# A change to a kernel

A Trainium2 kernel in Tile for eight cores. Each change is traced through the code before it is run; then its result is given, and at the end why.

## The inputs

From the reference program:

~~~python
D_MODEL = 1024
BATCH = 1
SEQ = 256
DEPTH = 2
GRID_W = 64
CTX_LEN = 256
HEAD_DIM = 64
N_HEADS = D_MODEL // 128
N_KV_HEADS = N_HEADS // 4
GQA_GROUP = N_HEADS // N_KV_HEADS
ATTN_WIDTH = N_HEADS * HEAD_DIM
KV_WIDTH = N_KV_HEADS * HEAD_DIM
WINDOW = 128
BLOCK = 128
ROPE_THETA = 10000.0
HYENA_ORDER = 2
HYENA_WIDTH = D_MODEL // 4
SHORT_CONV = 3
FILTER_BANDS = 16
FILTER_EMB = 2 * FILTER_BANDS + 1
FILTER_HIDDEN = 64
DECAY_TARGET = 1e-2
FAST_DECAY_PCT = 0.3
SLOW_DECAY_PCT = 1.5
FNET_WIDTH = D_MODEL // 4
FNET_GROUPS = 4
FNET_GROUP_DIM = FNET_WIDTH // FNET_GROUPS
N_BRANCHES = 3
Q_END = ATTN_WIDTH
K_END = Q_END + KV_WIDTH
V_END = K_END + KV_WIDTH
HY_END = V_END + (HYENA_ORDER + 1) * HYENA_WIDTH
FN_END = HY_END + FNET_WIDTH
IN_WIDTH = FN_END + N_BRANCHES * D_MODEL
D_FF = 256 * ((8 * D_MODEL // 3 + 255) // 256)
N_EXPERTS = 8
TOP_K = 2
EPS = 1e-6
kernel_name = "hybrid_dit_swa_hyena_fnet_moe"
~~~

The reference program's inputs, by name, type and shape, before any split over the cores:

~~~text
x: bfloat16 [1, 256, 1024]
c: bfloat16 [1, 1024]
ctx: bfloat16 [1, 256, 1024]
c_ctx: bfloat16 [1024]
w_ada: bfloat16 [2, 1024, 6144]
b_ada: bfloat16 [2, 6144]
norm1_g: bfloat16 [2, 1024]
norm2_g: bfloat16 [2, 1024]
w_in: bfloat16 [2, 1024, 4864]
q_norm_g: bfloat16 [2, 64]
k_norm_g: bfloat16 [2, 64]
attn_sink: bfloat16 [2, 8]
hy_conv_w: bfloat16 [2, 3, 1, 768]
hy_conv_b: bfloat16 [2, 768]
hy_filt_w1: bfloat16 [2, 33, 64]
hy_filt_b1: bfloat16 [2, 64]
hy_filt_freq1: bfloat16 [2, 64]
hy_filt_w2: bfloat16 [2, 64, 64]
hy_filt_b2: bfloat16 [2, 64]
hy_filt_freq2: bfloat16 [2, 64]
hy_filt_w3: bfloat16 [2, 64, 1024]
hy_bias: bfloat16 [2, 2, 256]
w_proj_attn: bfloat16 [2, 512, 1024]
w_proj_hyena: bfloat16 [2, 256, 1024]
w_proj_fnet: bfloat16 [2, 256, 1024]
w_out: bfloat16 [2, 1024, 1024]
ffn_w_gate: bfloat16 [1, 1024, 2816]
ffn_w_up: bfloat16 [1, 1024, 2816]
ffn_w_down: bfloat16 [1, 2816, 1024]
moe_router: bfloat16 [1, 1024, 8]
moe_w_gate: bfloat16 [1, 8, 1024, 2816]
moe_w_up: bfloat16 [1, 8, 1024, 2816]
moe_w_down: bfloat16 [1, 8, 2816, 1024]
~~~

## The kernel

This version passes the check below. Parts that the changes do not touch are left out, as marked.

~~~python
import math
import numpy as np
import concourse.bass as bass
from concourse import mybir
F32, F16, BF, I32 = mybir.dt.float32, mybir.dt.float16, mybir.dt.bfloat16, mybir.dt.int32
AF = mybir.ActivationFunctionType
ALU = mybir.AluOpType
AX = mybir.AxisListType
GROUPS = [list(range(8))]
D, L, FS, EPS = 1024, 256, 352, 1e-6
FCH = [(0, 128), (128, 128), (256, 96)]
FFS = 1.0 / 16.0
CAP = 96
NX = 80
FLIGHT = 4200
TWO_PI = 2.0 * math.pi
MAGIC = 1.5 * 2.0**23
def input_shard_spec():
    w = ("core_a", "core_b", "hbm")
    return {
        "x": (None, w, None),
        "ctx": (None, w, None),
# ... lines 23 to 50 left out
    def tp(m):
        return m.reshape(2, 128, -1).transpose(1, 0, 2)
# ... lines 53 to 89 left out
def kernel(tc, ins, outs):
# ... lines 91 to 100 left out
    with es:
        sb = es.enter_context(tc.sbuf_pool(name="sb", bufs=1))
        wpool = es.enter_context(tc.sbuf_pool(name="wp", bufs=1))
        mpool = es.enter_context(tc.sbuf_pool(name="mp", bufs=1))
        ps = es.enter_context(tc.psum_pool(name="ps", bufs=8))
        ET = mybir.EngineType
        es.enter_context(tc.manual_schedule(engines={ET.PE, ET.DVE, ET.Activation, ET.SP}))
        cnt = [0]
        def T(shape, dt, name, tag=None, bufs=None):
            cnt[0] += 1
            kw = {}
            if bufs:
                kw["bufs"] = bufs
            return sb.tile(shape, dt, name=f"{name}_{cnt[0]}", tag=tag or f"{name}_{cnt[0]}", **kw)
        def P(shape, dt=F32):
            cnt[0] += 1
            return ps.tile(shape, dt, name=f"ps_{cnt[0]}", tag="ps")
        def M(shape, dt, name, offset, bufs=1):
            cnt[0] += 1
            return mpool.tile(shape, dt, name=f"{name}_{cnt[0]}", tag=f"m_{name}", offset=offset, bufs=bufs)
        def W(shape, dt, name, offset):
            return wpool.tile(shape, dt, name=name, tag=name, offset=offset)
        V, A, G, PE = nc.vector, nc.scalar, nc.gpsimd, nc.tensor
        pid = nc.sync.partition_id()
        def bc(ap, shape):
            return ap.to_broadcast(shape)
        S, X = nc.sync, nc.scalar
# ... lines 128 to 133 left out
        S.dma_start(out=xs[0:32, :], in_=ins["x"][0])
        X.dma_start(out=identf[:], in_=id_d[:, :])
        S.dma_start(out=xs[32:64, :], in_=ins["ctx"][0])
        X.dma_start(out=cond[0:8, :], in_=ins["c"][0, :].rearrange("(k p) -> k p", p=128))
        X.dma_start(out=cond[8:16, :], in_=ins["c_ctx"][:].rearrange("(k p) -> k p", p=128))
        KB = 1024
# ... lines 140 to 143 left out
        S.dma_start(out=wa0[:], in_=ada[0, :, bass.ds(pid * 256, 256)].rearrange("(k p) c -> p k c", p=128))
# ... lines 145 to 148 left out
        S.dma_start(out=z66[:], in_=z66_d[:, :])
# ... lines 150 to 171 left out
        def hold(d, on):
            tc.add_manual_dep(d.ins, on.ins.name, mybir.DependencyInfo(mybir.DependencyClass.Sync, mybir.DependencyReason.DATA), reason="paced load")
        def bulk(dst, src, n=1, after=None):
            m = dst.shape[1] // n
            for i in range(n):
# ... lines 177 to 179 left out
                for e, sz in reversed(chain):
                    room -= sz
                    if room < 0:
                        if paced[0]:
                            hold(d, e)
                        break
                if after is not None:
                    hold(d, after)
                chain.append((d, size))
        def win_tile(l, offset):
            w = W([128, 8, 736], BF, f"win{l}", offset)
            src = ins["w_in"][l].rearrange("(k p) c -> p k c", p=128)
            def mixcols(after=None):
                for g in range(3):
                    bulk(w[:, :, 256 + 32 * g:288 + 32 * g], src[:, :, bass.ds(pid * 32 + (768 + 256 * g), 32)], after=after)
            def qkcols(after=None):
                bulk(w[:, :, 0:64], src[:, :, bass.ds(pid * 64, 64)], 1, after)
                bulk(w[:, :, 64:128], src[:, :, bass.ds((pid // 4) * 64 + 512, 64)])
                bulk(w[:, :, 128:192], src[:, :, bass.ds((pid // 4) * 64 + 640, 64)])
                bulk(w[:, :, 192:256], src[:, :, bass.ds((pid // 2) * 64 + 1536, 64)])
            def gatecols(after=None):
                bulk(w[:, :, 352:736], src[:, :, bass.ds(pid * 384 + 1792, 384)], 2, after=after)
            return w, mixcols, qkcols, gatecols
        win0, mixcols0, qkcols0, gatecols0 = win_tile(0, 24 * KB)
        S.dma_start(out=cwr[:], in_=ins["hy_conv_w"].rearrange("l j o (g c) -> (l j o) g c", g=3)[:, :, bass.ds(pid * 32, 32)])
        S.dma_start(out=cbrow[96:97].rearrange("p l (g c) -> p l g c", g=3), in_=ins["hy_conv_b"].rearrange("l (g c) -> l g c", g=3)[:, :, bass.ds(pid * 32, 32)].unsqueeze(0))
# ... lines 206 to 215 left out
        def proj_tile(l, offset):
            wp = W([128, 8, 1024], BF, f"wproj{l}", offset)
            wo = W([128, 8, 1024], BF, f"wout{l}", offset + 16 * KB)
            def load(after=None, late=None):
                bulk(wp[:, 4:6, :], ins["w_proj_hyena"][l].rearrange("(p b) c -> p b c", b=2), after=after)
                bulk(wp[:, 6:8, :], ins["w_proj_fnet"][l].rearrange("(p b) c -> p b c", b=2))
                bulk(wp[:, 0:4, :], ins["w_proj_attn"][l].rearrange("(p b) c -> p b c", b=4), 2)
                bulk(wo[:, 0:4], ins["w_out"][l].rearrange("(k p) c -> p k c", p=128)[:, 0:4], 2)
                bulk(wo[:, 4:8], ins["w_out"][l].rearrange("(k p) c -> p k c", p=128)[:, 4:8], 2, late)
            return wp, wo, load
        def load_wa1(after=None):
            bulk(wa1[:], ada[0, :, bass.ds(pid * 512 + 2048, 512)].rearrange("(k p) c -> p k c", p=128), 2, after)
        def load_wa2(after=None):
            bulk(wa2[:], ada[1, :, bass.ds(pid * 768, 768)].rearrange("(k p) c -> p k c", p=128), 4, after)
        fgu = W([128, 8, 2, FS], BF, "fgu", 68 * KB)
        fdn = W([128, 3, 1024], BF, "fdn", 80 * KB)
        def load_ffn(after=None):
            for q, n in enumerate(("ffn_w_gate", "ffn_w_up")):
                bulk(fgu[:, :, q, :], ins[n][0].rearrange("(k p) f -> p k f", p=128), 2, after)
            bulk(fdn[:, 0:2, :], ins["ffn_w_down"][0, 0:256].rearrange("(k p) c -> p k c", p=128))
            bulk(fdn[0:96, 2:3, :], ins["ffn_w_down"][0:1, 256:352].rearrange("o p c -> p o c"))
        wp0, wo0, load_proj0 = proj_tile(0, 36 * KB)
        win1, mixcols1, qkcols1, gatecols1 = win_tile(1, 92 * KB)
        def first_loads(after):
            hold(S.dma_start(out=w3[:], in_=ins["hy_filt_w3"].rearrange("l h (a c) -> (l h) a c", a=4)[:, :, bass.ds(pid * 32, 32)]), after)
            S.dma_start(out=core[:], in_=core_d[bass.ds(pid, 1)].rearrange("r p h f -> (r p) h f"))
            paced[0] = True
# ... lines 243 to 268 left out
        def rsqrt(dst, var, shape, tag):
            t_ = T(shape, F32, "nw" + tag, tag="nw" + tag, bufs=2)
            V.tensor_scalar(dst.bitcast(I32), var.bitcast(I32), -0.5, 1597463007.0, ALU.mult, ALU.add)
            for _ in range(2):
                V.tensor_tensor(t_[:], dst, dst, ALU.mult)
                V.scalar_tensor_tensor(t_[:], t_[:], -0.5, var, ALU.mult, ALU.mult)
                V.scalar_tensor_tensor(dst, t_[:], 1.5, dst, ALU.add, ALU.mult)
        RSQ = AF.Abs_reciprocal_sqrt
        def table(f):
            A.activation(wt[:], epsc[:], f)
        mods = T([128, 2, 6, 8, 2], F32, "mods")
        def ada_mm(dst, w, nch):
            p_ = P([128, nch, 4])
            for j in range(nch):
                for k in range(8):
                    PE.matmul(p_[:, j, :], w[:, k, 128 * j:128 * j + 128], cmov[:, k, :], start=(k == 0), stop=(k == 7))
            V.tensor_copy(dst, p_[:, :, 0:2])
            V.tensor_tensor(dst, p_[:, :, 2:4], dst, ALU.add)
        def xch(dst, src, pattern, kind, stream=None, sizes=None):
            ds, ss_ = (dst, src) if isinstance(dst, list) else ([dst], [src])
            kw = {"stream": stream} if stream else {}
            with tc.collective(replica_groups=GROUPS, shared_outs=ds, sems=1, **kw) as cc:
                (recv,) = cc.sems
                inc = 0
                for d_, s_ in zip(ds, ss_):
                    inc += cc.remote_dma_broadcast_einops(d_, s_, remote_sem=recv, sizes=sizes, **{kind: pattern})
                cc.wait_inc(recv, inc, acquire=ds)
        modA = T([128, 2, 2], F32, "modA")
        modAr = T([128, 8, 2, 2], F32, "modAr")
        def scale_vec(l, i):
            a = T([128, 2, 8], F32, "sv")
            g = vecT[:, 16 * i + 8 * l:16 * i + 8 * l + 8]
            V.scalar_tensor_tensor(a[:], mods[:, l, 3 * i + 1].rearrange("p k c -> p c k"), 1.0, bc(g.unsqueeze(1), [128, 2, 8]), ALU.add, ALU.mult)
            return a
        def ck(ap):
            return ap.rearrange("p c k t -> p (c k) t")
        def rms(x, nC):
            sq = T([128, nC, 8, 32], BF, "sq", tag="sq")
            sp = P([128, nC, 32])
            for hv in range(2):
                A.activation(sq[:, :, 4 * hv:4 * hv + 4], x[:, 0:nC, 4 * hv:4 * hv + 4], AF.Square)
                for k in range(4 * hv, 4 * hv + 4):
                    PE.matmul(sp[:], onesb[:], sq[:, :, k], start=(k == 0), stop=(k == 7))
            rstd = T([128, nC, 32], F32, "rstd", tag="rstd")
            A.activation(rstd[:], sp[:], RSQ, scale=1.0 / D, bias=epsc[:])
            return rstd
        h_i = [None, None]
        def shift_bc(l, i, nC):
            return bc(mods[:, l, 3 * i].rearrange("p k c -> p c k")[:, 0:nC].unsqueeze(3), [128, nC, 8, 32])
# ... lines 318 to 331 left out
        def warm(n, mov=None):
            pw = P([128, 512])
            for i in range(n):
                PE.matmul(pw[:], ident16[:], spec[:, 0:512] if mov is None else mov, start=True, stop=True)
# ... lines 336 to 371 left out
        def sin_stage(p_, s):
            t_ = T([128, 256], F32, "sn_t", tag="xa")
            V.tensor_scalar(t_[:], p_[:], fv[:, s:s + 1], fv[:, 2 + s:3 + s], ALU.mult, ALU.add)
            r_ = T([128, 256], F32, "sn_r", tag="xh")
            V.tensor_scalar(r_[:], t_[:], MAGIC, MAGIC, ALU.add, ALU.subtract)
            V.tensor_tensor(t_[:], t_[:], r_[:], ALU.subtract)
            o_ = T([128, 256], F32, "sn_o", tag="y1")
            A.activation(o_[:], t_[:], AF.Sin, scale=6.283185)
            return o_
# ... lines 381 to 399 left out
        hT = hT0
# ... lines 401 to 427 left out
        def spectra():
# ... lines 429 to 440 left out
            for l in range(2):
# ... lines 442 to 447 left out
                G.tensor_scalar(kb[:, 0:2], kb[:, 2:4], -1.0, None, ALU.mult)
                KA.append(ka)
                KBt.append(kb)
        def mods_rest(l, w, nch, m0):
            mb = T([128, nch, 2], F32, "modB")
            mr = T([128, 8, nch, 2], F32, "modBr")
            ada_mm(mb[:], w, nch)
            xch(mr[:], mb[:], "R p j c -> S p R j c", "repeat", stream="mod")
            def finish():
                V.tensor_tensor(mods[:, l, m0:].rearrange("p m k c -> p (m k) c").rearrange("p (r j) c -> p r j c", j=nch), mr[:],
                                bc(bT[:, l, m0:].rearrange("p m k -> p (m k)").rearrange("p (r j) -> p r j", j=nch).unsqueeze(3), [128, 8, nch, 2]), ALU.add)
            return finish
# ... lines 460 to 465 left out
        GC, GS, QG, SNK, HB, CD = [], [], [], [], [], []
        for l in range(2):
# ... lines 468 to 471 left out
            for hf in range(2):
# ... lines 473 to 476 left out
                for h in range(2):
                    G.tensor_tensor(sv[:, :, :, h], bc(rv[:, :, h].unsqueeze(1), [128, 2, 2, 16]), gv[:, :, :, 1 - h], ALU.mult)
            GC.append(gc)
            GS.append(gs)
            QG.append(g_)
            s_ = T([128, 2], F32, "snkf")
            G.tensor_copy(s_[:, 0:1], snk[:, l:l + 1])
            G.tensor_scalar(s_[:, 1:2], s_[:, 0:1], -1.0, None, ALU.mult)
            SNK.append(s_)
            cd = T([97, 3, 96], BF, "cd")
            G.memset(cd[96:97], 0.0)
            for j in range(3):
                V.tensor_scalar(cd[0:96, j], identf[0:96, 0:96], cwf[:, 3 * l + j:3 * l + j + 1], None, ALU.mult)
            G.tensor_copy(cd[96:97, 1], cbrow[96:97, l])
            CD.append(cd)
        def mixer(l, hT, win, wp, wo, xT, nC, after_half=None):
            t = 32 * nC
            n = 256 * nC
            q1 = 0 if nC == 2 else 1
            def mov(k):
                return hT[:, 0:nC, k]
# ... lines 498 to 529 left out
            for c in range(2):
                q0 = 0 if c < nC else 1
                hi = 256 if c < nC else 192
                p_ = P([128, 2, 256])
                for hf in range(2):
                    for k in range(8):
                        PE.matmul(p_[:, hf, 64 * q0:hi], hT[:, c, k, 128 * hf:128 * hf + 128], win[:, k, 64 * q0:hi], start=(k == 0), stop=(k == 7))
                qps.append(p_[:, :, 0:128].rearrange("p h (q d) -> p h q d", q=2))
                sqq = T([128, 2, 2, 64], F32, "sqq", tag="sqq", bufs=2)
                A.activation(sqq[:, :, q0:2], qps[c][:, :, q0:2], AF.Square)
                V.tensor_reduce(ss[:, c, :, q0:2], sqq[:, :, q0:2], AX.X, ALU.add)
                A.activation(v16[:, c, :, 0:hi - 128], p_[:, :, 128:hi], AF.Copy)
                qk_norm(c, q0)
            pc = P([128, 2 * nC, 96])
# ... lines 544 to 553 left out
            gps = {}
            def gates(b, lo=0, hi=8):
                if lo == 0:
                    gps[b] = P([128, n])
                for k in range(lo, hi):
                    PE.matmul(gps[b][:], win[:, k, 352 + 128 * b:480 + 128 * b], mov(k), start=(k == 0), stop=(k == 7))
                if hi == 8:
                    A.activation(gth[:, :, b].rearrange("p s (c t) -> p s c t", c=nC), gps[b][:].rearrange("p (c s t) -> p s c t", c=nC, t=32), AF.Tanh, scale=0.5)
            def hy_forward(o, z, z16):
                tb = T([128, nC, 2, 32], F32, "tb", tag="tb")
                G.tensor_tensor(tb[:].rearrange("p c h f -> p (c h) f"), z.rearrange("p c h f -> p (c h) f"), bc(HBf[l][:, o].unsqueeze(1), [128, 2 * nC, 32]), ALU.mult)
                pz = P([128, 4, nC, 32])
                for s, off in enumerate([0, 128, 256, 384]):
                    for hf in range(2):
                        PE.matmul(pz[:, s], dft[:, hf, off:off + 128], z16[:, :, hf, :], start=(hf == 0), stop=(hf == 1))
                return tb, pz
            def hy_spectrum(o, pz):
                kav = KA[l][:, :, 32 * o:32 * o + 32]
                kbv = KBt[l][:, :, 32 * o:32 * o + 32]
                y1 = T([128, 4, nC, 32], F32, "y1", tag="y1")
                y2 = T([128, 4, nC, 32], F32, "y2", tag="y2")
                V.tensor_tensor(y1[:], pz[:], bc(kav.unsqueeze(2), [128, 4, nC, 32]), ALU.mult)
                V.tensor_tensor(y2[:, 0:2], pz[:, 2:4], bc(kbv[:, 0:2].unsqueeze(2), [128, 2, nC, 32]), ALU.mult)
                V.tensor_tensor(y2[:, 2:4], pz[:, 0:2], bc(kbv[:, 2:4].unsqueeze(2), [128, 2, nC, 32]), ALU.mult)
                y16 = T([128, 4, nC, 32], F16, "y16", tag="y16")
                V.tensor_tensor(y16[:], y1[:], y2[:], ALU.add)
                return y16
            def hy_inverse(o, y16, tb, dst):
                pi = P([128, 2, nC, 32])
                for hf in range(2):
                    for s in range(4):
                        PE.matmul(pi[:, hf], idft[:, s, 128 * hf:128 * hf + 128], y16[:, s], start=(s == 0), stop=(s == 3))
                zn = T([128, nC, 2, 32], F32, "zn", tag="zn", bufs=2)
                V.tensor_tensor(zn[:], pi[:].rearrange("p h c f -> p c h f"), tb[:], ALU.add)
                V.tensor_tensor(dst, zn[:], uc[:, :, :, 32 * o:32 * o + 32], ALU.mult)
            def scores(c):
                nk = 512 if c == 0 else 256
                sps = []
                for hf in range(2):
                    s_ = P([128, nk])
                    PE.matmul(s_[:], qT[:, c, 128 * hf:128 * hf + 128], kTf[:, 512 - nk:512], start=True, stop=(c == 1))
                    if c == 0:
                        o_ = 128 * (1 - hf)
                        PE.matmul(s_[:, o_:o_ + 128], identb[:], maskb[:, hf], start=False, stop=True)
                    sps.append(s_)
                return sps
            def softmax(c, sps):
# ... lines 601 to 613 left out
            def normalise(c, pp, sm, es_):
                nk = 512 if c == 0 else 256
                V.tensor_tensor(sm[:], sm[:], es_[:], ALU.add)
                V.reciprocal(sm[:], sm[:])
                for hf in range(2):
                    V.tensor_scalar(pp[:, hf, 0:nk], pp[:, hf, 0:nk], sm[:, hf:hf + 1], None, ALU.mult)
            def flip(c, pp):
                nkc = 4 if c == 0 else 2
                pt = P([128, 2, nkc, 128], F16)
                for hf in range(2):
                    for kc in range(nkc):
                        PE.transpose(pt[:, hf, kc], pp[:, hf, 128 * kc:128 * kc + 128], ident16[:])
                pT = M([128, 2, 4, 128], F16, "pT", 16384, bufs=2)
                V.tensor_copy(pT[:, 0, 0:nkc], pt[:, 0])
                A.activation(pT[:, 1, 0:nkc], pt[:, 1], AF.Copy)
                return pT
            oT = P([64, 2, 256])
            def weigh(c, pT):
                nkc = 4 if c == 0 else 2
                for kc in range(nkc):
                    kg = kc + 4 - nkc
                    PE.matmul(oT[:, c].rearrange("p (h q) -> p h q", h=2), v16[:, kg // 2, kg % 2, 0:64], pT[:, :, kc], start=(kc == 0), stop=(kc == nkc - 1))
# ... lines 636 to 738 left out
        def gate_vec(l, i, c_):
            gt = T([128, 2, 8], F32, "gt")
            V.tensor_scalar(gt[:], mods[:, l, 3 * i + 2].rearrange("p k c -> p c k"), c_, None, ALU.mult)
            return gt
        def resid(xT, y, gt, nC):
            xn = T([128, nC, 8, 32], F32, "xn", tag="xn", bufs=2)
            gv = gt[:, 0:nC].rearrange("p c k -> p (c k)").unsqueeze(2)
            V.tensor_tensor(ck(xn[:]), ck(y[:]), bc(gv, [128, 8 * nC, 32]), ALU.mult)
            V.tensor_tensor(xn[:], xn[:], xT[:, 0:nC], ALU.add)
            return xn
        HBf = []
        for l in range(2):
            hb = T([128, 2, 32], F32, "hbf")
            G.tensor_copy(hb[:], hbias[:, l])
            HBf.append(hb)
        def reduce_tokens(send, nC):
            rc = T([128, 8, nC, 8, 32], F16, "rc", tag="hT")
            xch(rc[:].rearrange("p r c k t -> p r (c k t)"), send[:].rearrange("p s c k t -> p s (c k t)"), "R p S f -> S p R f", "rearrange")
            p_ = P([128, nC, 8, 32])
            for r in range(8):
                PE.matmul(p_[:].rearrange("p c k t -> p (c k t)"), ident16[:], rc[:, r].rearrange("p c k t -> p (c k t)"), start=(r == 0), stop=(r == 7))
            return p_
# ... lines 761 to 780 left out
        for hv in range(2):
# ... lines 782 to 791 left out
            xch(rc.rearrange("p r c k t -> p r (c k t)"), send[:].rearrange("p s c k t -> p s (c k t)"), "R p S f -> S p R f", "rearrange", stream=f"ff{hv}")
            rcs.append(rc)
        table(RSQ)
        gt2 = gate_vec(0, 1, 1.0 / FFS)
# ... lines 796 to 805 left out
        def load_egu(e):
            w = W([128, 8, 2, FS], BF, f"egu{e}", e * 11264)
            nc.sync.dma_start(out=w[:, :, 0, :], in_=ins["moe_w_gate"][0, e].rearrange("(k p) f -> p k f", p=128))
            nc.sync.dma_start(out=w[:, :, 1, :], in_=ins["moe_w_up"][0, e].rearrange("(k p) f -> p k f", p=128))
            egu[e] = w
        wp1, wo1, load_proj1 = proj_tile(1, 24 * KB)
        load_proj1()
        gu, wd = {}, {}
        GU_OFF = [0, 8, 16, 56, 68, 76, 84, 92, 24, 32, 40]
        WD_OFF = [64, 100, 48, 52, 0, 4, 8, 12, 16, 20, 56]
        ew = [ins[n][0, 0] for n in ("moe_w_gate", "moe_w_up", "moe_w_down")]
        def load_gu(i, off, sfx="", after=None):
            w = M([128, 8, 2, 256], BF, "gux", 4224) if sfx else W([128, 8, 2, 256], BF, f"gu{i}", off)
            for q in range(2):
                (S.dma_start if sfx else bulk)(w[:, :, q], ew[q][:, 256 * i:256 * i + 256].rearrange("(k p) f -> p k f", p=128), **({} if sfx else dict(after=after)))
            return w
        def load_wd(i, off, sfx="", after=None):
            w = M([128, 2, 1024], BF, "wdx", 12416) if sfx else W([128, 2, 1024], BF, f"wd{i}", off)
            (S.dma_start if sfx else bulk)(w[:], ew[2][256 * i:256 * i + 256].rearrange("(k p) c -> p k c", p=128), **({} if sfx else dict(after=after)))
            return w
        def half_gu(i, q, after=None):
            if i not in gu:
                gu[i] = W([128, 8, 2, 256], BF, f"gu{i}", GU_OFF[i] * KB)
            bulk(gu[i][:, :, q], ew[q][:, 256 * i:256 * i + 256].rearrange("(k p) f -> p k f", p=128), after=after)
        def get_gu(i, after=None):
            gu[i] = load_gu(i, GU_OFF[i] * KB, after=after)
        def get_wd(i, after=None):
            wd[i] = load_wd(i, WD_OFF[i] * KB, after=after)
        get_gu(0, fs_i)
        a11 = scale_vec(1, 0)
        hT3 = norm_mod(x2, 1, 0, 2, a11)
        get_gu(1, h_i[0])
        get_gu(2)
        get_gu(3)
        get_wd(0)
        get_gu(4)
        get_gu(5)
        a21 = scale_vec(1, 1)
        gt3 = gate_vec(1, 1, 0.5)
        shc = T([128, 8], F16, "shc")
        V.tensor_copy(shc[:], mods[:, 1, 3, :, 0])
        psr = P([8, 128], F16)
        PE.transpose(psr[:], shc[:], ident16[:])
        shr = T([8, 128], F16, "shr")
        A.activation(shr[:], psr[:], AF.Copy)
        pcr = P([32, 8])
        for k in range(8):
            PE.matmul(pcr[:], shc[:, k:k + 1].to_broadcast([128, 32]), rtr[:, k], start=(k == 0), stop=(k == 7))
        rtc = T([32, 8], F32, "rtc")
        V.tensor_copy(rtc[:], pcr[:])
        sq3 = T([128, 8, 32], BF, "sq3", tag="sq")
        xa3 = T([128, 8, 32], F16, "xa3", tag="h")
        def start_norm(hv, x):
            r = slice(4 * hv, 4 * hv + 4)
            A.activation(sq3[:, r], x[:, 0, r], AF.Square)
            V.tensor_tensor(xa3[:, r], x[:, 0, r], bc(a21[:, 0, r].unsqueeze(2), [128, 4, 32]), ALU.mult)
        x3 = mixer(1, hT3, win1, wp1, wo1, x2, 1, start_norm)
        hm = T([32, 1024], F16, "hm", tag="th", bufs=2)
        hall = T([128, 4096], F16, "hall", tag="hT")
        actx = hall[:, 2048:3808].rearrange("p (i n) -> p i n", i=22)
        hall = hall[:, 0:2048].rearrange("p (b f) -> p b f", b=2)
        ssp, plg = P([32, 1]), P([32, 8])
        pth = []
        def rows(q):
            pth.append(P([32, 4, 128], F16))
            for k in range(4):
                PE.transpose(pth[q][:, k], xa3[:, 4 * q + k], ident16[:])
        rows(0)
        for k in range(8):
            PE.matmul(ssp[:], sq3[:, k], onesb[:, 0:1], start=(k == 0), stop=(k == 7))
        for k in range(8):
            PE.matmul(plg[:], xa3[:, k], rtr[:, k], start=(k == 0), stop=(k == 7))
        rows(1)
        V.tensor_copy(hm[:, 0:512], pth[0][:].rearrange("p k d -> p (k d)"))
        rs3 = T([32, 1], F32, "rs3")
        A.activation(rs3[:], ssp[:], RSQ, scale=1.0 / D, bias=epsc[0:32])
        hm_i = A.activation(hm[:, 512:1024], pth[1][:].rearrange("p k d -> p (k d)"), AF.Copy)
        table(AF.Tanh)
        cmb = T([32, 8, 3], F32, "cmb")
        lg = T([32, 8], F32, "lg")
        V.scalar_tensor_tensor(lg[:], plg[:], rs3[:], rtc[:], ALU.mult, ALU.add)
        m8 = T([32, 8], F32, "m8")
        V.max(m8[:], lg[:])
        V.tensor_scalar(cmb[:, :, 0], lg[:], m8[:, 1:2], None, ALU.subtract)
        cm_i = V.scalar_tensor_tensor(cmb[:, :, 1], lg[:], m8[:, 0:1], cmb[:, :, 0], ALU.subtract, ALU.add)
        G.tensor_copy(cmb[:, :, 2], rs3[:].to_broadcast([32, 8]))
        cin = T([128, 2, 3], F32, "cin")
        xch(hall[:, :, 0:512], hm[:, 0:512], "R (a b) f -> S (R a) b f", "repeat", sizes={"b": 2}, stream="ha")
        xch(cin[:], cmb[:], "R (a b) S f -> S (R a) b f", "rearrange", sizes={"b": 2}, stream="cmb")
        xch(hall[:, :, 512:1024], hm[:, 512:1024], "R (a b) f -> S (R a) b f", "repeat", sizes={"b": 2}, stream="hb")
        half_gu(7, 1, hm_i)
        flight[0] = 2 * FLIGHT
        for i in range(8, 11):
            get_gu(i)
        for i in range(1, 11):
            get_wd(i)
        ovs = M([128, 2, 1024], F16, "ovs", 16512)
        G.memset(ovs[:], 0.0)
        gtrow = T([CAP, 512], F16, "gtrow", tag="v16")
        x3r = T([64, 2, 256], F32, "x3r", tag="xT")
        def shift_rows(n):
            ph = [P([128, 4, n]) for _ in range(2)]
            for q in range(2):
                PE.matmul(ph[q][:], shr[:], bc(ident16[0:8, 4 * q:4 * q + 4].unsqueeze(2), [8, 4, n]), start=True, stop=False)
            return ph
        def gather(ph, sel, hg):
            for q in range(2):
                for k in range(4):
                    for b in range(2):
                        PE.matmul(ph[q][:, k], hall[:, b, 512 * q + 128 * k:512 * q + 128 * k + 128], sel[:, b], start=False, stop=(k == 3 and b == 1))
                if q == 0:
                    V.tensor_copy(hg[:, 0:4], ph[q][:])
                else:
                    A.activation(hg[:, 4:8], ph[q][:], AF.Copy)
        px3 = P([64, 2, 256])
        def turn_x3(lo, hi):
            for k in range(lo, hi):
                q = (k // 2) % 2
                PE.transpose(px3[32 * q:32 * q + 32, k // 4, 128 * (k % 2):128 * (k % 2) + 128], x3[:, 0, k], identf[:])
        turn_x3(0, 2)
        ph = shift_rows(CAP)
        pgt = P([CAP, 512])
        for k in range(4):
            dg = T([128, 128], F16, "dg", tag="gcd", bufs=2)
            V.tensor_scalar(dg[:], identf[:], gt3[:, 0, k:k + 1], None, ALU.mult)
            PE.matmul(pgt[:, 128 * k:128 * k + 128], ones16[:, 0:CAP], dg[:], start=True, stop=True)
        mk = T([128, 3], F16, "mk")
        V.memset(mk[:, 0:1], 0.0)
        V.tensor_scalar(mk[:, 1:3], cin[:, :, 0], 0.0, None, ALU.is_ge)
        mr = T([128, 2], F32, "mr")
        V.scalar_tensor_tensor(mr[:], cin[:, :, 0], 0.0, cin[:, :, 2], ALU.is_ge, ALU.mult)
        ppos = P([128, 4])
        PE.matmul(ppos[:, 0:2], tri16, mk[:, 1:3], start=True, stop=False)
        PE.matmul(ppos[:, 0:2], ones16[:], mk[:, 0:2], start=False, stop=True)
        PE.matmul(ppos[:, 2:4], ones16[:], mk[:, 1:3], start=True, stop=True)
        turn_x3(2, 8)
        sel = T([128, 2, CAP], F16, "sel", tag="z16")
        for b in range(2):
            V.tensor_scalar(sel[:, b], iota[:, 0:CAP], ppos[:, b:b + 1], mr[:, b:b + 1], ALU.is_equal, ALU.mult)
        hg = T([128, 8, CAP], F16, "hg", tag="xh")
        gather(ph, sel, hg)
        pos = T([128, 4], F32, "pos")
        V.tensor_copy(pos[:], ppos[:])
        cw = T([128, 2], F32, "cw")
        A.activation(cw[:], cin[:, :, 1], AF.Tanh, scale=0.5)
        V.scalar_tensor_tensor(cw[:], cw[:], 1.0, mk[:, 1:3], ALU.add, ALU.mult)
        def weighted(p, n, tag):
            w = T([128, 2, n], F16, "selw", tag=tag)
            for b in range(2):
                V.tensor_scalar(w[:, b], iota[:, 0:n], p[:, b:b + 1], cw[:, b:b + 1], ALU.is_equal, ALU.mult)
            return w
        def turn(w, n, tag):
            pst = P([n, 256], F16)
            for b in range(2):
                PE.transpose(pst[:, 128 * b:128 * b + 128], w[:, b], ident16[:])
            r = T([n, 256], F16, "swT", tag=tag)
            A.activation(r[:], pst[:], AF.Copy)
            return r
        ntok = T([128, 1], F32, "ntok")
        V.tensor_tensor(ntok[:], pos[:, 2:3], pos[:, 3:4], ALU.add)
        nti = T([128, 1], I32, "nti")
        V.tensor_copy(nti[:], ntok[:])
        selw = weighted(pos, CAP, "zo")
        act = M([128, 22, CAP], F16, "acte", 0)
        def overflow():
            for q, lo in enumerate(range(CAP, 256, NX)):
                pos2 = T([128, 2], F32, f"pos2{q}")
                V.tensor_scalar(pos2[:], pos[:, 0:2], -float(lo), None, ALU.add)
                selx = T([128, 2, NX], F16, "selx", tag="tb")
                for b in range(2):
                    V.tensor_scalar(selx[:, b], iota[:, 0:NX], pos2[:, b:b + 1], mr[:, b:b + 1], ALU.is_equal, ALU.mult)
                swx = turn(weighted(pos2, NX, "rn"), NX, "fT")
                hgx = T([128, 8, NX], F16, "hgx", tag="uc")
                gather(shift_rows(NX), selx, hgx)
                for i in range(11):
                    w = load_gu(i, None, f"x{q}")
                    pgx = P([NX, 2, 256])
                    for k in range(8):
                        PE.matmul(pgx[:], hgx[:, k], w[:, k], start=(k == 0), stop=(k == 7))
                    tx = T([NX, 256], F32, "tx", tag="y1")
                    A.activation(tx[:], pgx[:, 0], AF.Tanh, scale=0.5)
                    V.scalar_tensor_tensor(tx[:], tx[:], 1.0, pgx[:, 0], ALU.add, ALU.mult)
                    ax = T([NX, 256], F16, "ax", tag="y16")
                    V.scalar_tensor_tensor(ax[:], tx[:], 0.5 * FFS, pgx[:, 1], ALU.mult, ALU.mult)
                    pax = P([128, 2, NX], F16)
                    for j in range(2):
                        PE.transpose(pax[:, j], ax[:, 128 * j:128 * j + 128], ident16[0:NX, 0:NX])
                    V.tensor_copy(actx[:, 2 * i:2 * i + 2], pax[:])
                pyx = [P([NX, 512]) for _ in range(2)]
                for i in range(11):
                    w = load_wd(i, None, f"x{q}")
                    for j in range(2):
                        for h in range(2):
                            PE.matmul(pyx[h][:], actx[:, 2 * i + j], w[:, j, 512 * h:512 * h + 512], start=(i + j == 0), stop=(i == 10 and j == 1))
                yx = T([NX, 1024], F16, "yx", tag="zz")
                for h in range(2):
                    V.tensor_copy(yx[:, 512 * h:512 * h + 512], pyx[h][:])
                pdx = P([128, 8, NX], F16)
                for k in range(8):
                    PE.transpose(pdx[:, k], yx[:, 128 * k:128 * k + 128], ident16[0:NX, 0:NX])
                dx = T([128, 8, NX], F16, "dx", tag="ff")
                V.tensor_tensor(dx[:], pdx[:], bc(gt3[:, 0].unsqueeze(2), [128, 8, NX]), ALU.mult)
                pbx = P([NX, 1024], F16)
                for k in range(8):
                    PE.transpose(pbx[:, 128 * k:128 * k + 128], dx[:, k], ident16[:])
                yx = T([NX, 1024], F16, "yx", tag="zz")
                V.tensor_copy(yx[:], pbx[:])
                for h in range(2):
                    for b in range(2):
                        p_ = P([128, 512])
                        PE.matmul(p_[:], swx[:, 128 * b:128 * b + 128], yx[:, 512 * h:512 * h + 512], start=True, stop=True)
                        dst = ovs[:, b, 512 * h:512 * h + 512]
                        V.tensor_tensor(dst, p_[:], dst, ALU.add)
        for i in range(11):
            w = gu[i]
            pp_ = P([128, 2, 2, CAP])
            for j in range(2):
                for q in range(2):
                    for k in range(8):
                        PE.matmul(pp_[:, q, j], w[:, k, q, 128 * j:128 * j + 128], hg[:, k], start=(k == 0), stop=(k == 7))
            th = T([128, 2, CAP], F32, "the", tag="sqq", bufs=2)
            A.activation(th[:], pp_[:, 0], AF.Tanh, scale=0.5)
            V.scalar_tensor_tensor(th[:], th[:], 1.0, pp_[:, 0], ALU.add, ALU.mult)
            V.scalar_tensor_tensor(act[:, 2 * i:2 * i + 2], th[:], 0.5 * FFS, pp_[:, 1], ALU.mult, ALU.mult)
            if i == 0:
                swT = turn(selw, CAP, "uT")
                V.tensor_copy(x3r[:], px3[:])
                A.activation(gtrow[:], pgt[:], AF.Copy)
        yd = T([128, 4, CAP], F16, "yd", tag="y1")
        ye = T([CAP, 1024], F16, "ye", tag="xa")
        psx = {}
        ya = [T([CAP, 512], F16, f"ya{j}", tag=["oF", "oA"][j]) for j in range(2)]
        def down_rows(j, lo, hi):
            py0 = P([CAP, 512])
            for i in range(lo, hi):
                PE.matmul(py0[:], act[:, i], wd[i // 2][:, i % 2, 0:512], start=(i == lo), stop=(i == hi - 1))
            V.tensor_tensor(ya[j][:], py0[:], gtrow[:], ALU.mult)
        down_rows(0, 0, 16)
        cnt_reg = nc.values_load(nti[0:1, 0:1], min_val=0, max_val=256)
        with tc.If(cnt_reg > CAP):
            overflow()
        pt = P([CAP, 512], F16)
        pd = {}
        def down(dc, lo=0, hi=22):
            if lo == 0:
                pd[dc] = P([128, CAP])
            p_ = pd[dc]
            for i in range(lo, hi):
                PE.matmul(p_[:], wd[i // 2][:, i % 2, 128 * dc:128 * dc + 128], act[:, i], start=(i == 0), stop=(i == 21))
            if hi < 22:
                return
            if dc % 2:
                V.tensor_scalar(yd[:, dc - 4], p_[:], gt3[:, 0, dc:dc + 1], None, ALU.mult)
            else:
                A.activation(yd[:, dc - 4], p_[:], AF.Copy, scale=gt3[:, 0, dc:dc + 1])
        down(4, 0, 16)
        down(5, 0, 16)
        down_rows(1, 16, 22)
        V.tensor_tensor(ye[:, 0:512], ya[0][:], ya[1][:], ALU.add)
        def flip_rows(lo, hi):
            for c in range(lo, hi):
                PE.transpose(pt[:, 128 * c:128 * c + 128], yd[:, c], ident16[:])
            V.tensor_copy(ye[:, 512 + 128 * lo:512 + 128 * hi], pt[:, 128 * lo:128 * hi])
        def add_overflow(h):
            psx[h] = [P([128, 512]) for _ in range(2)]
            for b in range(2):
                PE.matmul(psx[h][b][:], ident16[:], ovs[:, b, 512 * h:512 * h + 512], start=True, stop=False)
        rc = T([128, 2, 2, 512], F16, "rc", tag="hT")
        def scatter(h):
            send = M([128, 2, 512], F16, f"send{h}", 4224 + 2048 * h)
            for b in range(2):
                PE.matmul(psx[h][b][:], swT[:, 128 * b:128 * b + 128], ye[:, 512 * h:512 * h + 512], start=False, stop=True)
            V.tensor_copy(send[:, 0], psx[h][0][:])
            A.activation(send[:, 1], psx[h][1][:], AF.Copy)
            xch(rc[:, h], send[:], "R (S a) b f -> S (R a) b f", "rearrange", sizes={"a": 16}, stream=f"s{h}")
        og = W([64, 8, 2, 256], BF, "og", 84 * KB)
        def finish(h):
            pf = P([64, 256])
            for i in range(4):
                q, b = i // 2, i % 2
                z0 = 33 - 32 * q - b
                PE.matmul(pf[:], zsel[:, z0:z0 + 64], rc[:, h, b, 256 * q:256 * q + 256], start=(i == 0), stop=(i == 3))
            ob = T([64, 256], BF, f"ob{h}", tag=["oH", "qT"][h])
            V.tensor_tensor(ob[:], pf[:], x3r[:, h], ALU.add)
            xch(og[:, :, h], ob[:], "R p f -> S p R f", "repeat", stream=f"o{h}")
        down(4, 16)
        add_overflow(0)
        down(5, 16)
        scatter(0)
        down(6)
        add_overflow(1)
        flip_rows(0, 2)
        down(7)
        flip_rows(2, 4)
        scatter(1)
        for h in range(2):
            finish(h)
        ov = out[0].rearrange("(r t) (h q f) -> h q t r f", t=32, h=2, q=2)
        for h in range(2):
            for q in range(2):
                [S, X][q].dma_start(out=ov[h, q], in_=og[32 * q:32 * q + 32, :, h])
~~~

## The check

Each version is built for the chip and then run in the instruction-level simulator with its race detector on. The run must end, and the outputs must be finite and agree with the reference within bounds. A version can fail by a data race, a semaphore race, a deadlock, NaN or inf, wrong values, a read of memory that it has not written, or a refusal by the build. The simulator fills memory that was never written with NaN and refuses most reads of bytes that still belong to an earlier tile. Tile gives a tile its slot at its first write; tiles of one tag take their slots in the order in which the code first writes them, while other ready work may be reordered; a deadlock over slots is found when the kernel is built.

## Change 1, to the kernel above

~~~diff
--- before.py
+++ after.py
@@ -1035,16 +1035,6 @@
         ye = T([CAP, 1024], F16, "ye", tag="xa")
         psx = {}
         ya = [T([CAP, 512], F16, f"ya{j}", tag=["oF", "oA"][j]) for j in range(2)]
-        def down_rows(j, lo, hi):
-            py0 = P([CAP, 512])
-            for i in range(lo, hi):
-                PE.matmul(py0[:], act[:, i], wd[i // 2][:, i % 2, 0:512], start=(i == lo), stop=(i == hi - 1))
-            V.tensor_tensor(ya[j][:], py0[:], gtrow[:], ALU.mult)
-        down_rows(0, 0, 16)
-        cnt_reg = nc.values_load(nti[0:1, 0:1], min_val=0, max_val=256)
-        with tc.If(cnt_reg > CAP):
-            overflow()
-        pt = P([CAP, 512], F16)
         pd = {}
         def down(dc, lo=0, hi=22):
             if lo == 0:
@@ -1058,10 +1048,22 @@
                 V.tensor_scalar(yd[:, dc - 4], p_[:], gt3[:, 0, dc:dc + 1], None, ALU.mult)
             else:
                 A.activation(yd[:, dc - 4], p_[:], AF.Copy, scale=gt3[:, 0, dc:dc + 1])
-        down(4, 0, 16)
-        down(5, 0, 16)
-        down_rows(1, 16, 22)
+        def down_rows(j, lo, hi):
+            py0 = P([CAP, 512])
+            for i in range(lo, hi):
+                PE.matmul(py0[:], act[:, i], wd[i // 2][:, i % 2, 0:512], start=(i == lo), stop=(i == hi - 1))
+            V.tensor_tensor(ya[j][:], py0[:], gtrow[:], ALU.mult)
+        down(4, 0, 12)
+        down(5, 0, 12)
+        down_rows(0, 0, 18)
+        cnt_reg = nc.values_load(nti[0:1, 0:1], min_val=0, max_val=256)
+        with tc.If(cnt_reg > CAP):
+            overflow()
+        down(4, 12, 20)
+        down(5, 12, 20)
+        down_rows(1, 18, 22)
         V.tensor_tensor(ye[:, 0:512], ya[0][:], ya[1][:], ALU.add)
+        pt = P([CAP, 512], F16)
         def flip_rows(lo, hi):
             for c in range(lo, hi):
                 PE.transpose(pt[:, 128 * c:128 * c + 128], yd[:, c], ident16[:])
@@ -1078,6 +1080,7 @@
             V.tensor_copy(send[:, 0], psx[h][0][:])
             A.activation(send[:, 1], psx[h][1][:], AF.Copy)
             xch(rc[:, h], send[:], "R (S a) b f -> S (R a) b f", "rearrange", sizes={"a": 16}, stream=f"s{h}")
+        ob_i = []
         og = W([64, 8, 2, 256], BF, "og", 84 * KB)
         def finish(h):
             pf = P([64, 256])
@@ -1086,11 +1089,11 @@
                 z0 = 33 - 32 * q - b
                 PE.matmul(pf[:], zsel[:, z0:z0 + 64], rc[:, h, b, 256 * q:256 * q + 256], start=(i == 0), stop=(i == 3))
             ob = T([64, 256], BF, f"ob{h}", tag=["oH", "qT"][h])
-            V.tensor_tensor(ob[:], pf[:], x3r[:, h], ALU.add)
+            ob_i.append(V.tensor_tensor(ob[:], pf[:], x3r[:, h], ALU.add))
             xch(og[:, :, h], ob[:], "R p f -> S p R f", "repeat", stream=f"o{h}")
-        down(4, 16)
+        down(4, 20)
         add_overflow(0)
-        down(5, 16)
+        down(5, 20)
         scatter(0)
         down(6)
         add_overflow(1)
@@ -1103,4 +1106,4 @@
         ov = out[0].rearrange("(r t) (h q f) -> h q t r f", t=32, h=2, q=2)
         for h in range(2):
             for q in range(2):
-                [S, X][q].dma_start(out=ov[h, q], in_=og[32 * q:32 * q + 32, :, h])
+                hold([S, X][q].dma_start(out=ov[h, q], in_=og[32 * q:32 * q + 32, :, h]), ob_i[1])
~~~

### Trace

**Step 1. The diff, hunk by hunk.**
- Hunk 1 takes `down_rows`, its first call, the `values_load`, the `tc.If` and `pt = P(...)` out of the place before `down`.
- Hunk 2 puts `down_rows` after `down`. The order becomes `down(4, 0, 12)`, `down(5, 0, 12)`, `down_rows(0, 0, 18)`, the If, `down(4, 12, 20)`, `down(5, 12, 20)`, `down_rows(1, 18, 22)`, and `pt` after the `ye` add. It touches PSUM tag `ps` (8 slots), `act`, `wd[0..10]`, `ya[0..1]`, `gtrow`.
- Hunk 3 adds the list `ob_i`.
- Hunk 4 appends the `ob` add to it, and the tails become `down(4, 20)` and `down(5, 20)`.
- Hunk 5 wraps the four output DMAs in `hold(..., ob_i[1])`.

**Step 2. Does every column sum still cover all 22 slices once?**
For dc = 4 the calls have i = 0..11, 12..19, 20..21. `start=(i == 0)` is true only at the first matmul, and `stop=(i == 21)` only at the last. `if hi < 22: return` leaves for hi = 12 and 20, so the evacuation into `yd[:, 0]` happens once, after slice 21. `if lo == 0` makes the tile once; lo = 12 and 20 fetch `pd[dc]`. dc = 5 is the same. dc = 6 and 7 run 0..21 whole.

`down_rows(0, 0, 18)` starts at 0 and stops at 17; `down_rows(1, 18, 22)` starts at 18 and stops at 21. Their sum in `ye[:, 0:512]` has every slice once, each half multiplied by `gtrow`. The start flag uses `i == lo`, so the second half is a fresh group in its own tile. The sums are whole.

**Step 3. Can another start clear the bits of an open group?**
Now pd4 and pd5 stay open while `down_rows(0)` and perhaps `overflow()` run matmuls with start=True. The Trainium skill's PSUM page says a first matmul clears the bits of its whole 2 KiB bank over its quadrants. Tiles of the PSUM pool are padded to one bank, so two live tiles do not share a bank. pd4 is alive until its evacuation after slice 21, hence no overflow tile can receive its bank. The bits of pd4 and pd5 survive the branch.

**Step 4. Are there enough PSUM slots, above all inside the branch?**
Before the expert loop ends, `px3` and `pgt` are read out at i = 0, `ppos` into `pos`, and `ph` into `hg`. First writes after the loop are pd4, pd5, py0: three slots. py0 is freed by the vector multiply into `ya[0]`, which needs only results written before the If.

Inside `overflow()` for q = 0 (lo = 96): `pst` 1, `ph` 2, then per i `pgx` and `pax`, then `pyx` 2, `pdx` 1, `pbx` 1, `p_` four in turn. Even a generous overlap of `pst`, `ph`, `pgx` and `pax` is 5; with pd4 and pd5 that is 7, and each is drained by code that follows at once. q = 1 (lo = 176) repeats it.

The branch writes far more than 8 tiles while pd4 is held. Would a strict rotation return to pd4's slot, whose release comes after the branch? Slots are taken from a free pool, not in rotation, so the held two are passed over and six remain. No slot cycle follows.

After the If: py0 of the second call makes three, freed into `ya[1]`. `add_overflow(0)` takes two, pd6 one, `add_overflow(1)` two, then `pt`, pd7 and the two `pf`. By `add_overflow(1)` pd4 and pd5 are evacuated, as both tails end before `scatter(0)`; at most psx 4, pd6, `pt`, pd7 are alive. That fits.

**Step 5. Did moving `pt` change who writes first?**
`pt` is first written in `flip_rows(0, 2)`, still after the definition and after `add_overflow(1)`. A slot comes at the first write, so the moved `tile()` call changes no order. Between the old and new place nothing names `pt`.

**Step 6. Are the SBUF operands of the earlier matmuls there before the If?**
`down(4, 0, 12)` reads `act` 0..11 from loop trips 0..5 and `wd[0..5]`. `down_rows(0, 0, 18)` reads `act` 16 and 17 from trip 8 and `wd[8]`, one tile more than before. All eleven `get_wd` calls stand above the expert loop, with wd4..wd9 at 0 to 24 KiB over gu0, gu1, gu2. Their loads wait for the loop's PE reads, which precede `down`. Could `wd[8]` at 16 KiB depend on the branch? It overlays gu2, read in trip 2, so no. The lines of `bulk` are partly left out, but its holds go to earlier items of `chain` or to `after`.

`gtrow` is written at i = 0, before `down_rows(0)`. `ya[0]` (tag `oF`) is still written before the If and `ya[1]` after; the printed tags in `overflow()` are tb, rn, fT, uc, y1, y16, zz and ff, so neither is overlaid there.

**Step 7. Tags shared with the branch.**
`yd` has tag `y1`, as does `tx` in `overflow()`. If `yd` were first written before the branch, `tx` would need its slot while `yd` waits for later reads. The parts moved ahead return at `hi < 22` and write no `yd`; the first `yd` write is in `down(4, 20)`, after the branch. `ye` (tag `xa`) is first written after `down_rows(1)`, also later. This question closes on `if hi < 22: return`.

M offsets: `gux` 4224..12416, `wdx` 12416..16512, `ovs` from 16512; `act` ends at 22·96·2 = 4224. So `act` stays intact for the rest of `down`.

**Step 8. The branch condition.**
`nti` is written by VectorE well above the expert loop; `values_load` moves only later. PE, DVE, Activation and SP follow code order, and the instructions before the If wait on nothing inside it. `ovs` is set to zero earlier and read in `add_overflow`, still after the If.

**Step 9. The holds on the output DMAs.**
`finish(0)` and `finish(1)` both run before the DMA loop, so `ob_i` has two entries and `ob_i[1]` exists. `hold` uses `d.ins` and `on.ins.name`; `first_loads` already passes an `S.dma_start` result, and `hm_i` is a compute result passed the same way. Does the wait form a circle? The add needs `pf`, `rc[:, 1]` and `x3r[:, 1]`, none of which needs the output DMAs. The DMA also keeps its own dependence on `og[:, :, h]` through `acquire=ds`. The edge is only an added wait: the h = 0 store may go later, and no wait was removed.

**Step 10. Engine legality.**
No new operand kind appears: PE writes PSUM, VectorE multiplies one PSUM input with SBUF `gtrow`, and the `ob` add is the old instruction with its result kept.

**Step 11. Forecast.**
No fault is found. The riskiest new access is the accumulation in pd4 and pd5 resumed after a branch full of PSUM allocations. It closes on slots taken from the free pool, each a bank of its own, with `start=(i == 0)`. What remains is the chance that the scheduler treats tiles held over the If otherwise, which would be a deadlock at the build. The version is expected to pass.

Verdict before the run: it passes the check (chance of passing: 84 in 100).

### Result

The version deadlocked.

~~~text
concourse.bass_interp.DeadlockException: Deadlock detected!
Tile rc_532_3177 (needed by I-3195, InstRemoteDMABroadcastHostgenTriggerAnt from kernel.py::290) is waiting for a slot of tag 'hT' of pool 'sb' (bufs=1); all of that tag's slots are held by hall_297_1768.
Tile ps_363_2417 (needed by I-2408, BassTileConditionalBlock from kernel.py::1060) is waiting for a slot of tag 'ps' of pool 'ps' (bufs=8); only 2 of that tag's slots are held (by ps_357_2348, ps_358_2361), but this control-flow block can't start until as many are free as its body uses.
If the tiles on a line above must be live at the same time, raise bufs= for their tag or give some of them another tag.
Core 0, ins I-3153, InstMatmult from kernel.py::1044 deadlocked waiting for instruction I-2408, BassTileConditionalBlock from kernel.py::1060 to start in instruction I-3153
Core 0, ins I-3154, InstMatmult from kernel.py::1044 deadlocked waiting for instruction I-3153, InstMatmult from kernel.py::1044 to start in instruction I-3154
Core 0, ins I-3155, InstMatmult from kernel.py::1044 deadlocked waiting for instruction I-3154, InstMatmult from kernel.py::1044 to start in instruction I-3155
Core 0, ins I-3162, InstMatmult from kernel.py::1044 deadlocked waiting for instruction I-3161, I
~~~

## Why change 1 failed

Another version passed the same check. Against the failing version:

~~~diff
--- before.py
+++ after.py
@@ -1035,6 +1035,16 @@
         ye = T([CAP, 1024], F16, "ye", tag="xa")
         psx = {}
         ya = [T([CAP, 512], F16, f"ya{j}", tag=["oF", "oA"][j]) for j in range(2)]
+        def down_rows(j, lo, hi):
+            py0 = P([CAP, 512])
+            for i in range(lo, hi):
+                PE.matmul(py0[:], act[:, i], wd[i // 2][:, i % 2, 0:512], start=(i == lo), stop=(i == hi - 1))
+            V.tensor_tensor(ya[j][:], py0[:], gtrow[:], ALU.mult)
+        down_rows(0, 0, 18)
+        cnt_reg = nc.values_load(nti[0:1, 0:1], min_val=0, max_val=256)
+        with tc.If(cnt_reg > CAP):
+            overflow()
+        pt = P([CAP, 512], F16)
         pd = {}
         def down(dc, lo=0, hi=22):
             if lo == 0:
@@ -1048,22 +1058,10 @@
                 V.tensor_scalar(yd[:, dc - 4], p_[:], gt3[:, 0, dc:dc + 1], None, ALU.mult)
             else:
                 A.activation(yd[:, dc - 4], p_[:], AF.Copy, scale=gt3[:, 0, dc:dc + 1])
-        def down_rows(j, lo, hi):
-            py0 = P([CAP, 512])
-            for i in range(lo, hi):
-                PE.matmul(py0[:], act[:, i], wd[i // 2][:, i % 2, 0:512], start=(i == lo), stop=(i == hi - 1))
-            V.tensor_tensor(ya[j][:], py0[:], gtrow[:], ALU.mult)
-        down(4, 0, 12)
-        down(5, 0, 12)
-        down_rows(0, 0, 18)
-        cnt_reg = nc.values_load(nti[0:1, 0:1], min_val=0, max_val=256)
-        with tc.If(cnt_reg > CAP):
-            overflow()
-        down(4, 12, 20)
-        down(5, 12, 20)
+        down(4, 0, 18)
+        down(5, 0, 18)
         down_rows(1, 18, 22)
         V.tensor_tensor(ye[:, 0:512], ya[0][:], ya[1][:], ALU.add)
-        pt = P([CAP, 512], F16)
         def flip_rows(lo, hi):
             for c in range(lo, hi):
                 PE.transpose(pt[:, 128 * c:128 * c + 128], yd[:, c], ident16[:])
@@ -1091,9 +1089,9 @@
             ob = T([64, 256], BF, f"ob{h}", tag=["oH", "qT"][h])
             ob_i.append(V.tensor_tensor(ob[:], pf[:], x3r[:, h], ALU.add))
             xch(og[:, :, h], ob[:], "R p f -> S p R f", "repeat", stream=f"o{h}")
-        down(4, 20)
+        down(4, 18)
         add_overflow(0)
-        down(5, 20)
+        down(5, 18)
         scatter(0)
         down(6)
         add_overflow(1)
~~~

The failing version opens two PSUM accumulators before the branch and closes them after it. `down(4, 0, 12)` and `down(5, 0, 12)` write `pd[4]` and `pd[5]`; both return at `if hi < 22: return`, so neither is drained until `down(4, 20)` and `down(5, 20)`. These are `ps_357_2348` and `ps_358_2361`: the counter that `T` and `P` share then gives 359 to `py0`, 360 to 362 to `pos2`, `selx` and `selw`, and 363 to `pst`, the tile that the block waits for.

The deciding rule is the message's: the block I-2408 "can't start until as many are free as its body uses". With `bufs=8` and two held, six slots are free. `overflow()` makes 33 PSUM tiles per trip, 66 over its two trips (lo = 96 and 176). The exact reservation is not printed, but it exceeds six.

The circle is this: the block waits for slots, the slots wait for the remaining matmuls and the drains, and matmul I-3153 waits for the block. The `hT` line is likely a consequence: `hall`, which `gather` reads inside the branch, cannot be released, so the later `rc` gets no slot.

The repair cures this. `down_rows(0, 0, 18)` and the If now precede both `down` calls, which become `down(4, 0, 18)` and `down(5, 0, 18)`. Only `py0` is written just before the block, and its multiply into `ya[0]` frees it without the branch. The first passing kernel had the same protection: its partial `down` calls followed the If.

On a chip. The build stops while the instructions are being ordered, so no program exists and nothing reaches a chip.

The trace in hindsight. Step 4 went wrong: "the held two are passed over and six remain. No slot cycle follows." It assumed that the body draws slots one at a time, as straight-line code does, and so compared a peak of 7 with 8. That a conditional is placed as one unit was not applied; as many slots of a tag as its body uses must be free, or already held by tiles that the body uses, before it starts.

The printed code showed the other half: the first release of `pd[4]` lies behind `if hi < 22: return`, after the If, while the passing kernel kept no `ps` tile open across `tc.If`.

Step 8 checked only that earlier instructions wait on nothing inside the block, not whether the block waits on something later. Step 7 put that question to `y1`, but not to `ps`. Step 11 named tiles held over the If as the remaining risk, yet forecast a pass.

The counts in steps 2 and 6 and the byte offsets in step 7 hold on recount.

To carry over. When a change moves work across a Tile `If`, list the tiles already written whose release comes after the block. As the message puts it, the block can't start until as many slots of a tag are free as its body uses, so such a tile, if the body does not use it, can close a cycle even where the body's own peak would fit.
